# A change to a kernel

A Trainium2 kernel in raw Bass. Each change is traced through the code before it is run; then its result is given, and at the end why.

## The inputs

From the reference program:

~~~python
D_MODEL = 1024
BATCH = 1
SEQ = 128
DEPTH = 1
DEC_BATCH = 1
DEC_SEQ = 1024
PAST_LEN = 128
GRID_W = 64
SSD_EXPAND = 2
D_SSD = SSD_EXPAND * D_MODEL
SSD_HEADDIM = 64
SSD_HEADS = D_SSD // SSD_HEADDIM
SSD_GROUPS = 8
D_STATE = 128
D_CONV = 5
SSD_CHUNK = 128
CONV_DIM = D_SSD + 2 * SSD_GROUPS * D_STATE
HGRN_HEADS = 8
HGRN_KDIM = 128
HGRN_FDIM = HGRN_HEADS * HGRN_KDIM
HGRN_WIDTH = D_MODEL
HGRN_VDIM = HGRN_WIDTH // HGRN_HEADS
HGRN_CHUNK = 16
N_BRANCHES = 2
IN_COLS = CONV_DIM + D_SSD + 2 * SSD_HEADS + HGRN_FDIM + 2 * HGRN_FDIM + 2 * HGRN_WIDTH + N_BRANCHES * D_MODEL
FFN_HIDDEN = ((8 * D_MODEL + 767) // 768) * 256
RMS_EPS = 1e-6
kernel_name = "hybrid_ssd_hgrn2_diffusion_step"
_drawn_inputs = setup_inputs
def setup_inputs(seed: int = 0) -> dict:
    key = jax.random.key(seed)
    ks = jax.random.split(key, 26)
    f32 = jnp.float32
    def nrm(k, shape, scale):
        return jax.random.normal(k, shape, f32) * scale
    dt0 = jnp.exp(jax.random.uniform(ks[13], (DEPTH, 2, SSD_HEADS), f32, math.log(1e-3), math.log(1e-1)))
    return {
        "x_prompt": nrm(ks[0], (BATCH, SEQ, D_MODEL), 1.0),
        "x_sample": nrm(ks[1], (DEC_BATCH, DEC_SEQ, D_MODEL), 1.0),
        "c": nrm(ks[2], (DEC_BATCH, D_MODEL), 1.0),
        "state_ssm": nrm(ks[3], (DEC_BATCH, DEPTH, 2, SSD_HEADS, SSD_HEADDIM, D_STATE), 0.3),
        "state_hgrn": nrm(ks[4], (DEC_BATCH, DEPTH, 2, HGRN_HEADS, HGRN_KDIM, HGRN_VDIM), 0.5),
        "c_ctx": nrm(ks[5], (D_MODEL,), 1.0),
        "norm_mix_w": 1.0 + nrm(ks[6], (DEPTH, D_MODEL), 0.02),
        "norm_ffn_w": 1.0 + nrm(ks[7], (DEPTH, D_MODEL), 0.02),
        "ada_w": nrm(ks[8], (DEPTH, D_MODEL, 6 * D_MODEL), 0.5 * D_MODEL ** -0.5),
        "ada_b": nrm(ks[9], (DEPTH, 6 * D_MODEL), 0.02),
        "w_in": nrm(ks[10], (DEPTH, D_MODEL, IN_COLS), D_MODEL ** -0.5),
        "ssd_conv_w": nrm(ks[11], (DEPTH, D_CONV, CONV_DIM), D_CONV ** -0.5),
        "ssd_conv_b": nrm(ks[12], (DEPTH, CONV_DIM), 0.02),
        "ssd_dt_bias": dt0 + jnp.log(-jnp.expm1(-dt0)),
        "ssd_a_log": jnp.log(jax.random.uniform(ks[14], (DEPTH, 2, SSD_HEADS), f32, 1.0, 16.0)),
        "ssd_d": 1.0 + nrm(ks[15], (DEPTH, SSD_HEADS), 0.1),
        "ssd_norm_w": 1.0 + nrm(ks[16], (DEPTH, D_SSD), 0.02),
        "hgrn_lower_bounds": nrm(ks[17], (DEPTH, 2, HGRN_FDIM), 1.0),
        "hgrn_norm_w": 1.0 + nrm(ks[18], (DEPTH, HGRN_WIDTH), 0.02),
        "w_ssd_out": nrm(ks[19], (DEPTH, D_SSD, D_MODEL), D_SSD ** -0.5),
        "w_hgrn_out": nrm(ks[20], (DEPTH, HGRN_WIDTH, D_MODEL), HGRN_WIDTH ** -0.5),
        "w_out": nrm(ks[21], (DEPTH, D_MODEL, D_MODEL), D_MODEL ** -0.5),
        "ffn_w1": nrm(ks[22], (DEPTH, D_MODEL, FFN_HIDDEN), D_MODEL ** -0.5),
        "ffn_w3": nrm(ks[23], (DEPTH, D_MODEL, FFN_HIDDEN), D_MODEL ** -0.5),
        "ffn_w2": nrm(ks[24], (DEPTH, FFN_HIDDEN, D_MODEL), FFN_HIDDEN ** -0.5),
        "norm_final_w": 1.0 + nrm(ks[25], (D_MODEL,), 0.02),
    }
def setup_inputs(seed=0):
    import zlib
    import numpy as np
    out = dict(_drawn_inputs(seed))
    spreads = {}
    factors = {'state_hgrn': 29.103,
     'norm_ffn_w': 8.0,
     'ssd_d': 8.0,
     'ssd_norm_w': 22.465,
     'hgrn_norm_w': 34.855,
     'norm_final_w': 7.698}
    for name, (base, spread) in spreads.items():
        noise = np.random.default_rng([zlib.crc32(name.encode()), seed]).standard_normal(out[name].shape)
        drawn = base * np.exp(spread * noise) if base else spread * noise
        out[name] = jnp.asarray(drawn.astype(out[name].dtype))
    for name, factor in factors.items():
        out[name] = (out[name] * factor).astype(out[name].dtype)
    return out
~~~

## The kernel

This version passes the check below. Parts that the changes do not touch are left out, as marked.

~~~python
from contextlib import ExitStack
import concourse.bass as bass
from concourse import mybir
F32 = mybir.dt.float32
F32R = mybir.dt.float32r
BF16 = mybir.dt.bfloat16
U8 = mybir.dt.uint8
ALU = mybir.AluOpType
ACT = mybir.ActivationFunctionType
P = 128
D = 1024
KT = D // P
CTX = 128
T = 1152
NC = T // P
NB = 3
BW = T // NB
CB = BW // P
GRID = 64
G = 8
HPG = 4
HD = 64
GW = HPG * HD
TAPS = 5
# ... lines 25 to 27 left out
COL_Q, COL_FF, COL_FB, COL_I, COL_G, COL_GATE = 6208, 7232, 8256, 9280, 10304, 11328
# ... lines 29 to 34 left out
SLOTS = 18
EDGE = 9
LEVELS = 7
# ... lines 38 to 44 stand in the diff
    return [i for i in (2 * slot, 2 * slot + 1) if 0 <= i < NSTEP]
# ... lines 46 to 49 left out
class Count:
    def __init__(self, sem, per_round=0, before=0):
        self.sem, self.per, self.before = sem, per_round, before
    def at(self, g, n):
        return n if g is None else g * self.per + (self.before + n)
class Chain:
    def __init__(self, sem, per_round=0, before=0):
        self.sem, self.per, self.before, self.n, self.g = sem, per_round, before, 0, 0
    def round(self, g):
        self.g, self.n = g, 0
    def add(self, ins):
        self.n += 1
        ins.then_inc(self.sem, 1)
        return ins
    def wait(self, eng):
        if self.n > 0:
            eng.wait_ge(self.sem, self.g * self.per + (self.before + self.n))
# ... lines 67 to 73 left out
def chunk(c):
# ... lines 75 to 83 stand in the diff
    with ExitStack() as ctx:
        def sb(name, shape, dt=F32, stack=ctx):
            return stack.enter_context(nc.sbuf_tensor(name, shape, dt))
        def sem(name):
            return ctx.enter_context(nc.semaphore(name))
        mem = {}
        cst = sb("cst", [P, K_W])
        vec = sb("vec", [P, V_END])
        mod = sb("mod", [P, 48, 2])
        raw = [sb(f"raw{i}", [P, KT, P]) for i in range(2)]
# ... lines 94 to 99 stand in the diff
            return x_prompt[0] if c == 0 else x_sample[0, (c - 1) * P:c * P, :]
# ... lines 101 to 106 left out
        with ExitStack() as keep_h:
            masks = sb("masks", [P, LEVELS, P], U8, keep_h)
# ... lines 109 to 120 left out
    cst, masks, vec, mod, banks, ident = m["cst"], m["masks"], m["vec"], m["mod"], m["banks"], m["ident"]
# ... lines 122 to 139 left out
    masks_in, masks_ok = sem("masks_in"), sem("masks_ok")
# ... lines 141 to 345 left out
def mixers(nc, scope, sb, sem, m):
    cst, masks, vec, raw, banks = m["cst"], m["masks"], m["vec"], m["raw"], m["banks"]
# ... lines 348 to 356 stand in the diff
    th = [sb(f"th{i}", [P, BW], F32, scope) for i in range(2)]
    x_t = sb("x_t", [P, 2, T], F32, scope)
    z_t = sb("z_t", [P, 2, T], F32, scope)
    b_t = sb("b_t", [P, T], F32, scope)
    c_t = sb("c_t", [P, T], F32, scope)
    fg = sb("fg", [P, 2, T], F32, scope)
    f_t, g_t = fg[:, 0, :], fg[:, 1, :]
    kq = sb("kq", [P, 4, T], F32, scope)
    kf_t, qb_t, qf_t, kb_t = (kq[:, i, :] for i in range(4))
# ... lines 366 to 381 stand in the diff
    hdec = sb("hdec", [P, 2, NC], F32, scope)
    between = kq[:, 1:3, :].rearrange("p a n -> p (a n)")
# ... lines 384 to 397 stand in the diff
        k_sum = kt_all[:, 0:T]
# ... lines 399 to 402 left out
        at = [sb(f"at{i}", [P, BW], F32, hgrn_scope) for i in range(NB)]
    decays, off = [fg[:, :, :], d_two], 0
    for n in (4, 8, 16, 32, 64):
# ... lines 406 to 418 stand in the diff
    th_ok = Count(sem("th_ok"), 8 * NB, 6 * NB)
    gate_stored = [sem("gate_stored0"), sem("gate_stored1")]
    v_turned, v_kept = sem("v_turned"), sem("v_kept")
    dt_act, dt_dve, dt_turned, dt_kept = sem("dt_act"), sem("dt_dve"), sem("dt_turned"), sem("dt_kept")
    f_log, f_lnk, fk_ready = sem("f_log"), sem("f_lnk"), sem("fk_ready")
# ... lines 424 to 437 stand in the diff
    ms_read = sem("ms_read")
    rstd_ok, y_final, y_stored, so_stored = sem("rstd_ok"), sem("y_final"), sem("y_stored"), sem("so_stored")
    hs_loaded, decay_ok = sem("hs_loaded"), Count(sem("decay_ok"), 2)
    up_ready = Count(sem("up_ready"), LEVELS * NB)
    ka_ready = Count(sem("ka_ready"), LEVELS * NB)
    kt_ready, kt_kept = Count(sem("kt_ready"), 6), Count(sem("kt_kept"), 6)
    kc_ready, kc_used = Count(sem("kc_ready"), 6), Count(sem("kc_used"), 6)
    lv_ready, lv_used = Count(sem("lv_ready"), NSTEP), Count(sem("lv_used"), NSTEP)
    merge_clear = sem("merge_clear")
    o_ready, o_kept = Count(sem("o_ready"), NB), Count(sem("o_kept"), NB)
    hms_ready, hms_kept = Count(sem("hms_ready"), NB), Count(sem("hms_kept"), NB, before=1)
# ... lines 449 to 466 left out
    A_COLS = [(COL_FF, P), (COL_FB, P), (COL_Q, P), (COL_G, P), (COL_GATE, P), (COL_I, P)]
    B_COLS = [(COL_Z, GW), (COL_B, P), (COL_C, P), (COL_X, GW), (COL_X + P, GW), (COL_Z + P, GW)]
    with nc.Block() as block:
        @block.sync
        def _(sp):
            def load(g, t, col, width=P):
                i, _, n = tile(g, t)
# ... lines 474 to 483 stand in the diff
                sp.dma_start(dst.rearrange("t p n -> p t n"), x_t[:, :, :]).then_inc(y_stored, 16)
# ... lines 485 to 488 left out
            def store_h(g):
                sp.wait_ge(kc_used.sem, kc_used.at(g, 6))
# ... lines 491 to 494 left out
            sp.dma_start(cols[:, 0:1], m["ssd_dt_bias"][0].rearrange("d (h a) -> (d h) a", a=1)
# ... lines 496 to 518 stand in the diff
            store_h(g)
# ... lines 520 to 525 left out
            sp.wait_ge(y_stored, 16 * G)
            sp.wait_ge(so_stored, 32 * G)
            sp.wait_ge(soh_stored, 32 * (G + 1))
            sp.wait_ge(o_stored, 16 * (G + 1))
# ... lines 530 to 532 left out
        def _(pe):
            def project(g, t, b, hb, cols_n=P):
# ... lines 535 to 541 left out
                for k in range(KT):
                    for j, (w, h) in enumerate(((w_hi, h_hi), (w_hi, h_lo), (w_lo, h_hi))):
# ... lines 544 to 557 stand in the diff
                    pe.wait_ge(st_loaded, (g + 1) * 32)
                    for j in range(4):
                        last = pe.transpose(S[3][:, j * P:(j + 1) * P], st_in[:, j, :], ident)
# ... lines 561 to 598 stand in the diff
                    pe.wait_ge(xp_ready.sem, xp_ready.at(g, NA1P + c + 1))
                    if c > 0:
# ... lines 601 to 607 stand in the diff
# ... lines 608 to 645 left out
            def hgrn(g, k):
# ... lines 647 to 705 left out
                if k == O_SLOT + 1:
                    for b in range(NB):
# ... lines 708 to 714 stand in the diff
            pe.wait_ge(dt_dve, DT_DVE)
            pe.wait_ge(dt_act, DT_ACT)
            for a, src in enumerate((dt_d, dt_e, dt_b)):
                for c in range(NC):
# ... lines 719 to 728 stand in the diff
                for k in slots:
                    project(g, k // NB, k % NB, k % NB)
                    ssd(g, k)
                    if k >= SLOTS - 2:
                        turn_v(g, k - (SLOTS - 2))
            early, late = range(0, EDGE), range(EDGE, SLOTS)
# ... lines 735 to 751 left out
        def _(act):
            ch = act_s
            def wait(count, g, n):
                act.wait_ge(count.sem, count.at(g, n))
# ... lines 756 to 823 left out
            def keep_v(g, b):
                bank = (S[5], S[2], S[5])[b]
                act.wait_ge(v_turned, g * NB + (b + 1))
                act.activation(v_tok[:, b * CB:(b + 1) * CB, :].rearrange("p c t -> p (c t)"), bank[:, 0:BW],
                               ACT.Copy).then_inc(v_kept, 1)
# ... lines 829 to 836 left out
            def ssd(g, k):
                if k == 1:
# ... lines 839 to 870 stand in the diff
                    wait(yt_made, g, CB * (b + 1))
                    if b == 0:
                        wait(y_ready, g, NC)
                    else:
                        wait(ms_ready, g, b)
# ... lines 876 to 882 stand in the diff
# ... lines 883 to 885 left out
                act.activation(rstd, rstd, ACT.Exp, scale=-0.5).then_inc(rstd_ok, 1)
# ... lines 887 to 964 left out
            for b in range(NB):
# ... lines 966 to 972 left out
                act.activation(dt_v[0:64, blk(b)], banks[ui][0:64, 0:BW], ACT.Identity,
                               bias=cols[:, 0:1]).then_inc(bank_free[ui], 1)
# ... lines 975 to 977 left out
            def dt_step(out, in_, f, **kw):
                dt.add(act.activation(out, in_, f, **kw))
                dt.wait(act)
            dt_step(cols[:, 2:3], cols[:, 1:2], ACT.Exp)
            dt_step(dt_a[0:64, :], dt_v[0:64, :], ACT.Abs)
            dt_step(dt_a[0:64, :], dt_a[0:64, :], ACT.Exp, scale=-1.0)
            dt_step(dt_a[0:64, :], dt_a[0:64, :], ACT.Ln, bias=cst[0:64, K_1:K_1 + 1])
            act.wait_ge(dt_dve, 2)
            dt_step(dt_d[0:64, :], dt_d[0:64, :], ACT.Ln)
            act.wait_ge(dt_dve, 14)
            dt_step(dt_e[0:64, :], dt_e[0:64, :], ACT.Exp)
            dt_step(dt_b[0:64, :], cum, ACT.Exp)
            assert dt.n == DT_ACT, dt.n
            for k in range(SLOTS):
                if k > 0 and (k - 1) // NB in CONV_TILES:
# ... lines 993 to 998 left out
            flat = tok[:, :, :, :].rearrange("p a c r -> p (a c r)")
# ... lines 1000 to 1008 stand in the diff
# ... lines 1009 to 1018 left out
                    if k % NB == 0:
                        high(g, 6 + k // NB + 1)
            early, late = range(0, EDGE), range(EDGE, SLOTS)
            ch.round(0)
            stage_a(0, early, None)
            with act.Fori(0, G - 1) as g:
                ch.g = g
                stage_a(g, late, None)
# ... lines 1027 to 1053 left out
        def _(dve):
            ch = dve_s
            def wait(count, g, n):
                dve.wait_ge(count.sem, count.at(g, n))
# ... lines 1058 to 1061 left out
            def low(g, t, width=P):
                i, _, n = tile(g, t)
                dve.wait_ge(w_high.sem, n + 1)
                dve.tensor_tensor(w_lo[i][:, :, 0:width], raw[i][:, :, 0:width],
                                  w_hi[i][:, :, 0:width].bitcast(F32), ALU.subtract).then_inc(w_split.sem, 1)
            def b_dest(k):
                t, b = b_tile(k)
                return (z_t[:, 0, blk(b)], b_t[:, blk(b)], c_t[:, blk(b)],
                        x_t[:, 0, blk(b)], x_t[:, 1, blk(b)], z_t[:, 1, blk(b)])[t]
# ... lines 1071 to 1078 stand in the diff
                t, b = b_tile(k)
# ... lines 1080 to 1101 left out
            def ssd(g, k):
# ... lines 1103 to 1121 left out
                if 7 <= k < 7 + NC:
# ... lines 1123 to 1141 left out
                    ins.then_inc(y_made.sem, 1)
                if 8 <= k < 8 + NC:
# ... lines 1144 to 1150 left out
                    dve.tensor_tensor(x_t[:, :, chunk(c)], x_t[:, :, chunk(c)], z_t[:, :, chunk(c)],
# ... lines 1152 to 1162 stand in the diff
                for e in range(2):
                    ins = dve.scalar_tensor_tensor(x_t[:, e, :], x_t[:, e, :], vec_g[:, 2 + e:3 + e], rstd,
# ... lines 1165 to 1167 left out
                ins.then_inc(y_final, 1)
# ... lines 1169 to 1259 left out
            def stage_a(g, slots):
                for k in slots:
                    ssd(g, k)
                    decay(g, k)
                    a_evac(g, k)
                    if k % NB == 1:
                        low(g, k // NB + 1)
# ... lines 1267 to 1279 stand in the diff
            dt.add(dve.tensor_scalar(dt_d[r, :], dt_c[r, :], 2.0 ** -60, None, ALU.max))
            dt.add(dve.tensor_scalar(cols[:, 3:4], cols[:, 2:3], -1.0, None, ALU.mult))
# ... lines 1282 to 1287 stand in the diff
                dt.add(dve.tensor_tensor_scan(back(cum, b, 32, 64), reset[32:64, :], back(dt_b, b, 32, 64), 0.0,
                                              ALU.mult, ALU.add))
            dve.wait_ge(dt_act, 5)
            dt.wait(dve)
            dt.add(dve.tensor_tensor(dt_d[r, :], dt_d[r, :], dt_v[r, :], ALU.min))
            dt.wait(dve)
            dt.add(dve.tensor_tensor(dt_d[r, :], dt_d[r, :], cum, ALU.subtract))
            for lo, hi, at_col in ((0, 32, P - 1), (32, 64, 0)):
                cv = cum[lo:hi, :].rearrange("p (c t) -> p c t", t=P)
                ev = dt_e[lo:hi, :].rearrange("p (c t) -> p c t", t=P)
# ... lines 1298 to 1306 stand in the diff
                ev = dt_b[lo:hi, :].rearrange("p (c t) -> p c t", t=P)[:, :, at_col:at_col + 1]
                iv = cst[lo:hi, K_ID:K_ID + 64].rearrange("p (a r) -> p a r", a=1)
                ov = v_tok[lo:hi, :, :].rearrange("p c t -> p (c t)")[:, 0:NC * 64].rearrange(
                    "p (c r) -> p c r", r=64)
                dt.add(dve.tensor_tensor(ov, iv.broadcast_to([32, NC, 64]), ev.broadcast_to([32, NC, 64]),
# ... lines 1312 to 1354 left out
        def _(pool):
            def wait(count, g, n):
                pool.wait_ge(count.sem, count.at(g, n))
            def some(v, i, n):
                cut = slice(i, i + n) if isinstance(i, int) else bass.ds(i, n)
                return v[(slice(None),) * (len(v.shape) - 1) + (cut,)]
            def gather_taps(g):
                t4 = vec[:, 0:V_CONVB + 32].rearrange("p (k t) -> p k t", t=32)
                for i, (at_col, n) in enumerate(((g + 16, 1), (g + 24, 1), (g * 2, 2))):
                    last = pool.tensor_copy(taps[:, i:i + n, :].rearrange("p t k -> p k t"), some(t4, at_col, n))
                last.then_inc(taps_ok, 1)
            def gather_group(g):
                pool.wait_ge(o_final, g + 1)
                for a in range(3):
                    src = tok[:, a, :, :].rearrange("p c (d h) -> p c d h", d=2)
                    dst = tok_g[:, a, :, :].rearrange("p c (d h) -> p c d h", d=2)
                    for d in range(2):
                        pool.tensor_copy(dst[:, :, d, :], some(src[:, :, d, :], g * 4, 4))
                src = dec[:, :, :].rearrange("p c (d h) -> p c d h", d=2)
                dst = dec_g[:, :, :].rearrange("p c (d h) -> p c d h", d=2)
                for d in range(2):
# ... lines 1376 to 1387 stand in the diff
                                          w.rearrange("p (h a) -> p h a", a=1).broadcast_to([P, HPG, HD]), ALU.mult)
            def ssd(g, k):
                if k == 0:
                    gather_group(g)
                if 1 <= k < 1 + NA1P:
                    p = k - 1
                    if p == 0:
                        pool.wait_ge(grp_ready, g + 1)
                    else:
# ... lines 1397 to 1416 stand in the diff
                    if lv == 0:
# ... lines 1418 to 1469 left out
    cst, mod, raw, banks, x_acc = m["cst"], m["mod"], m["raw"], m["banks"], m["x_acc"]
    ones, w_src = m["ones"], m["w_src"]
# ... lines 1472 to 1524 left out
            def load(name, i, s):
                I = it(name, i)
                sp.wait_ge(w_split, I * 2 + (s + 1))
                kt = KT
                if name == "s1":
                    src = w_src(m["w_ssd_out"][0, 0:D, :], i * 256 + s * P)
                elif name == "s2":
                    src = w_src(m["w_ssd_out"][0, D:2 * D, :], i * 256 + s * P)
                elif name == "h":
                    src = w_src(m["w_hgrn_out"][0], i * 256 + s * P)
                elif name == "o":
                    src = w_src(m["w_out"][0], i * 256 + s * P)
                elif name[0:2] == "up":
                    c0 = int(name[2]) * KT * P
                    src = w_src((m["ffn_w1"], m["ffn_w3"])[s][0], i * P + c0)
                else:
                    c = int(name[4])
                    kt = HCH[c]
                    src = w_src(m["ffn_w2"][0, c * D:c * D + kt * P, :], i * 256 + s * P)
                sp.dma_start(raw[s][:, 0:kt, :], src).then_inc(w_in[s], 16)
# ... lines 1545 to 1750 left out
                    def scaled(u):
                        b, k = divmod(u, KT)
                        dve.wait_ge(rstd_done, b + 1)
                        if u >= 3:
                            dve.wait_ge(parts, PARTS["up"] + u - 2)
                        for who, lo, hi in ranges(b):
                            last = dve.scalar_tensor_tensor(
                                gate[(b * KT + k) % 3][:, lo - b * BW:hi - b * BW], x_acc[:, k, lo:hi],
                                mod[:, 32 + k, who:who + 1], stage[b][:, lo - b * BW:hi - b * BW],
                                ALU.mult, ALU.mult)
                        last.then_inc(t_done, 1)
# ... lines 1762 to 1785 left out
def last_norm(nc, scope, sb, sem, m):
    cst, banks, x_acc, ident = m["cst"], m["banks"], m["x_acc"], m["ident"]
# ... lines 1788 to 1792 left out
    lns, rstds, scaled = sem("lns"), sem("rstds"), sem("scaled")
    stored = [sem(f"stored{i}") for i in range(3)]
    with nc.Block() as block:
# ... lines 1796 to 1831 left out
        def _(dve):
            dve.wait_ge(w_here, 16)
            for c in range(NC):
# ... lines 1835 to 1842 left out
                for j in range(2):
                    dve.scalar_tensor_tensor(out[c % 3][:, j * 512:(j + 1) * 512], banks[2 * (c % 4) + j][:, :],
                                             stat[:, c, 0:1], w_all[:, j * 512:(j + 1) * 512], ALU.mult,
                                             ALU.mult).then_inc(scaled, 1)
# ... lines 1847 to 1850 left out
def constants(np):
    cst = np.zeros((P, K_W), np.float32)
# ... lines 1853 to 1869 stand in the diff
    from concourse.bass_utils import run_bass_kernel_spmd
# ... lines 1871 to 1881 left out
~~~

## The check

Each version is built for the chip and then run in the instruction-level simulator with its race detector on. The run must end, and the outputs must be finite and agree with the reference within bounds. A version can fail by a data race, a semaphore race, a deadlock, NaN or inf, wrong values, a read of memory that it has not written, or a refusal by the build. The simulator fills memory that was never written with NaN and refuses most reads of bytes that still belong to an earlier tile.

## Change 1, to the kernel above

~~~diff
--- before.py
+++ after.py
@@ -38,7 +38,7 @@
 NSTEP = (LEVELS + 1) * NB
 TURNS = [("kf", 0), ("kb", 2), ("kf", 1), ("kb", 1), ("kf", 2), ("kb", 0)]
 TURN_SLOT, SUM_SLOT, O_SLOT = 12, 13, 15
-ACT_ROUND, DVE_ROUND, DT_ACT, DT_DVE = 10, 125, 7, 19
+ACT_ROUND, DVE_ROUND, DT_ACT, DT_DVE = 10, 143, 7, 17
 def level(i):
     return i // NB, i % NB
 def steps_in(slot):
@@ -75,9 +75,9 @@
     return slice(c * P, (c + 1) * P)
 def ranges(b):
     return [(0, 0, CTX), (1, CTX, BW)] if b == 0 else [(1, b * BW, (b + 1) * BW)]
-K_ID, K_ONE, K_RESET = 0, 128, 256
-K_FOLD, K_EPS, K_EPS4, K_1, K_W = 640, 704, 705, 706, 708
-def build(nc, cst_in, neg_in, masks_in, x_prompt, x_sample, c_in, state_ssm, state_hgrn, c_ctx, norm_mix_w, norm_ffn_w,
+K_ID, K_ONE = 0, 128
+K_FOLD, K_EPS, K_EPS4, K_1, K_W = 256, 288, 289, 290, 292
+def build(nc, cst_in, sides_in, masks_in, x_prompt, x_sample, c_in, state_ssm, state_hgrn, c_ctx, norm_mix_w, norm_ffn_w,
           ada_w, ada_b, w_in, ssd_conv_w, ssd_conv_b, ssd_dt_bias, ssd_a_log, ssd_d, ssd_norm_w, hgrn_norm_w,
           w_ssd_out, w_hgrn_out, w_out, ffn_w1, ffn_w3, ffn_w2, norm_final_w,
           y_prompt, y_sample, new_ssm, new_hgrn):
@@ -94,6 +94,7 @@
         banks = [ctx.enter_context(nc.psum_tensor(f"bank{i}", [P, 512], F32)) for i in range(8)]
         y_dram = nc.dram_tensor("y_scratch", [24, P, T], F32, kind="Internal").ap()
         gate_dram = nc.dram_tensor("gate_scratch", [16, P, T], F32, kind="Internal").ap()
+        cum_dram = nc.dram_tensor("cum_scratch", [G, NC, 2, HPG, P], F32, kind="Internal").ap()
         x_dram = nc.dram_tensor("x_scratch", [KT, P, T], F32, kind="Internal").ap()
         ident, ones = cst[:, K_ID:K_ID + P], cst[:, K_ONE:K_ONE + P]
         def x_rows(c):
@@ -348,9 +349,9 @@
     ident, ones = m["ident"], m["ones"]
     h_hi, h_lo, w_src = m["h_hi"], m["h_lo"], m["w_src"]
     w_in, y_dram, gate_dram = m["w_in"][0], m["y_dram"], m["gate_dram"]
+    cum_dram = m["cum_dram"]
     S = banks[2:8]
     LV_BANKS = (S[1], S[3], S[4], S[2], S[0], S[5])
-    reset = cst[:, K_RESET:K_RESET + BW]
     w_hi = [sb(f"w_hi{i}", [P, KT, P], F32R, scope) for i in range(2)]
     w_lo = [sb(f"w_lo{i}", [P, KT, P], F32R, scope) for i in range(2)]
     acc = [sb(f"acc{i}", [P, BW], F32, scope) for i in range(2)]
@@ -366,16 +367,15 @@
     q_t = sb("q_t", [P, T], F32, scope)
     s_t = sb("s_t", [P, T], F32, scope)
     v_tok = sb("v_tok", [P, NC, P], F32, scope)
-    cum_hl = sb("cum_hl", [P, T], F32R, scope)
     tok = sb("tok", [P, 3, NC, 64], F32, scope)
     dec = sb("dec", [P, NC, 64], F32, scope)
     tok_g = sb("tok_g", [P, 3, NC, 8], F32, scope)
     dec_g = sb("dec_g", [P, NC, 8], F32, scope)
-    sel = sb("sel", [P, 8, P], F32R, scope)
+    dts = sb("dts", [P, NC, 32], F32, scope)
+    dts_g = sb("dts_g", [P, NC, HPG], F32, scope)
     taps = sb("taps", [P, 4, TAPS + 1], F32, scope)
     vec_g = sb("vec_g", [P, 5], F32, scope)
-    id_bf = sb("id_bf", [P, P], BF16, scope)
-    neg_bf = [sb(f"neg_bf{d}", [P, P], BF16, scope) for d in range(2)]
+    sides = sb("sides", [P, 2, P], U8, scope)
     cols = sb("cols", [64, 4], F32, scope)
     st_in = sb("st_in", [P, 4, P], F32, scope)
     so_h = sb("so_h", [P, 2, P], F32, scope)
@@ -384,14 +384,13 @@
     s_b = between[:, 0:(NC - 1) * GW].rearrange("p (c n) -> p c n", n=GW)
     s_f = between[:, (NC - 1) * GW:NC * GW]
     with ExitStack() as ssd_scope:
-        xb = [sb(f"xb{i}", [P, 512], F32, ssd_scope) for i in range(4)]
+        xb = sb("xb", [P, NC, BW], F32, ssd_scope)
         xp = sb("xp", [P, 2, GW], F32, ssd_scope)
         t_off = sb("t_off", [P, 512], F32, ssd_scope)
         y_tok = t_off[:, 0:GW]
-        me = sb("me", [P, 2048], F32, ssd_scope)
-        mm = me[:, 0:1024].rearrange("p (e n) -> p e n", e=2)
-        ex = me[:, 1024:2048]
-        rstd = me[:, 2048 - T:2048]
+        mm = sb("mm", [P, 2, 512], F32, ssd_scope)
+        cumb = sb("cumb", [P, 3, 8 * P], F32, ssd_scope)
+        rstd = cumb[:, :, :].rearrange("p a n -> p (a n)")[:, 0:T]
     with ExitStack() as hgrn_scope:
         kt_all = sb("kt_all", [P, 4 * BW], F32, hgrn_scope)
         ktok = [kt_all[:, i * BW:(i + 1) * BW] for i in range(4)]
@@ -406,13 +405,14 @@
         decays.append(fg[:, :, off:off + T // n])
         off += T // n
     decays.append(hdec[:, :, :])
+    reset = acc[1][:, :]
     dt_v, dt_a, dt_b, dt_c, dt_d, dt_e = f_t, g_t, kf_t, kb_t, q_t, s_t
     cum = x_t[0:64, 0, :]
     w_landed = m["w_landed"]
     w_high, w_split = Count(sem("w_high"), TILES_GROUP), Count(sem("w_split"), TILES_GROUP)
     unit_done = Count(sem("unit_done"), UNITS_GROUP)
     bank_free = [sem("bank_free0"), sem("bank_free1")]
-    cols_in, cols_ok, bf_ok = sem("cols_in"), sem("cols_ok"), sem("bf_ok")
+    cols_in, sides_ok, reset_ok = sem("cols_in"), sem("sides_ok"), sem("reset_ok")
     taps_ok = sem("taps_ok")
     silu_done = Count(sem("silu_done"), 4 * NB, 4 * NB)
     tap_done = Count(sem("tap_done"), 4 * NB, 4 * NB)
@@ -424,14 +424,15 @@
     q_ready = sem("q_ready")
     act_s = Chain(sem("act_step"), ACT_ROUND)
     dve_s = Chain(sem("dve_step"), DVE_ROUND)
-    NTR, NA1, NA1P = 1 + 7 + NC, 7, 4
+    NTR, NA1P = 1 + NC, 4
     st_loaded = sem("st_loaded")
     tr_ready, tr_kept = Count(sem("tr_ready"), NTR), Count(sem("tr_kept"), NTR)
-    grp_ready, sel_ready = sem("grp_ready"), sem("sel_ready")
+    grp_ready = sem("grp_ready")
     xp_ready = Count(sem("xp_ready"), NA1P + NC)
     ctb_ready, ctb_used = Count(sem("ctb_ready"), NA1P), Count(sem("ctb_used"), NA1P)
-    arg_ready, exp_ready = Count(sem("arg_ready"), NC), Count(sem("exp_ready"), NC)
-    sum_ready, m_ready = Count(sem("sum_ready"), NC), Count(sem("m_ready"), NC)
+    cum_done, cum_stored, cum_in = sem("cum_done"), sem("cum_stored"), [sem(f"cum_in{i}") for i in range(3)]
+    cb_ready, exp_ready = Count(sem("cb_ready"), NC), Count(sem("exp_ready"), NC)
+    m_ready = Count(sem("m_ready"), NC)
     y_ready, y_made = Count(sem("y_ready"), NC), Count(sem("y_made"), NC)
     yt_ready, yt_made = Count(sem("yt_ready"), NC), Count(sem("yt_made"), NC)
     sq_ready, ms_ready = Count(sem("sq_ready"), NB), Count(sem("ms_ready"), NB)
@@ -474,10 +475,22 @@
                 if not (g is None and t < 2):
                     sp.wait_ge(w_split.sem, n - 1)
                 sp.dma_start(raw[i][:, :, 0:width], w_src(w_in, col, width)).then_inc(w_landed[i], 16)
-            def stage_a(g, tiles):
-                for t in tiles:
-                    base, step = A_COLS[t]
-                    load(g, t, g * step + base)
+            def load_a(g, t):
+                base, step = A_COLS[t]
+                load(g, t, g * step + base)
+            def load_cum(g, c):
+                if c >= 3:
+                    sp.wait_ge(m_ready.sem, m_ready.at(g, c - 2))
+                src = cum_dram[g:g + 1, c] if isinstance(g, int) else cum_dram[bass.ds(g, 1), c]
+                sp.dma_start(cumb[:, c % 3, :], src.rearrange("a d h t -> a (d h t)").broadcast_to([P, 8 * P])
+                             ).then_inc(cum_in[c % 3], 16)
+            def stage_a(g):
+                for t in (2, 3, 4):
+                    load_a(g, t)
+                load_cum(g, 3)
+                load_a(g, 5)
+                for c in (4, 5, 6):
+                    load_cum(g, c)
             def stores(g, last):
                 sp.wait_ge(y_final, g + 1)
                 dst = y_dram[2 * g:2 * g + 2] if isinstance(g, int) else y_dram[bass.ds(g * 2, 2)]
@@ -496,23 +509,40 @@
                          ).then_inc(cols_in, 16)
             sp.dma_start(cols[:, 1:2], m["ssd_a_log"][0].rearrange("d (h a) -> (d h) a", a=1)
                          ).then_inc(cols_in, 16)
-            sp.dma_start(acc[0][:, 0:2 * P], m["neg_in"].rearrange("p d i -> p (d i)")).then_inc(cols_in, 16)
+            sp.dma_start(acc[0][:, 0:2 * P], m["sides_in"].rearrange("p d i -> p (d i)")).then_inc(cols_in, 16)
             for t, (col, _) in enumerate(PRO_COLS):
+                if t == 4:
+                    sp.wait_ge(cum_done, 1)
+                    for d in range(2):
+                        for c in range(NC):
+                            sp.dma_start(cum_dram[:, c, d], cum[32 * d:32 * d + 32, chunk(c)]).then_inc(cum_stored, 16)
                 if t >= 2:
                     load(None, t, col)
-            early, late = range(0, EDGE // NB), range(EDGE // NB, 6)
-            stage_a(0, early)
+            sp.wait_ge(cum_stored, 16 * 2 * NC)
+            for c in range(3):
+                load_cum(0, c)
+            load_a(0, 0)
+            load_a(0, 1)
             with sp.Fori(0, G - 1) as g:
-                stage_a(g, late)
+                stage_a(g)
                 for t, (base, step) in enumerate(B_COLS):
+                    if t == 1:
+                        load_cum(g, 7)
+                        load_cum(g, 8)
                     if t == 3:
                         stores(g, False)
+                        for c in range(3):
+                            load_cum(g + 1, c)
                     load(g, 6 + t, g * step + (base + step))
+                load_a(g + 1, 0)
+                load_a(g + 1, 1)
                 store_h(g)
-                stage_a(g + 1, early)
             g = G - 1
-            stage_a(g, late)
+            stage_a(g)
             for t in range(8):
+                if t == 1:
+                    load_cum(g, 7)
+                    load_cum(g, 8)
                 if t == 4:
                     stores(g, True)
                 load(g, 6 + t, COL_GATE + D + t * P)
@@ -544,14 +574,10 @@
                         last = pe.matmul(out, w[i][:, k, 0:cols_n], h[:, k, blk(hb)],
                                          start=(k == 0 and j == 0), stop=(k == KT - 1 and j == 2))
                 last.then_inc(unit_done.sem, 1)
-            def turn_xb(c, bank, with_cb):
+            def turn_xb(c, bank):
                 for e in range(2):
-                    last = pe.transpose(bank[:, e * P:(e + 1) * P], x_t[:, e, chunk(c)], ident)
-                last = pe.transpose(bank[:, GW:GW + P], b_t[:, chunk(c)], ident)
-                if with_cb:
-                    last = pe.matmul(bank[:, GW + P:GW + 2 * P], b_t[:, chunk(c)], c_t[:, chunk(c)],
-                                     start=True, stop=True)
-                return last
+                    pe.transpose(bank[:, e * P:(e + 1) * P], x_t[:, e, chunk(c)], ident)
+                return pe.transpose(bank[:, GW:GW + P], b_t[:, chunk(c)], ident)
             def ssd(g, k):
                 if k == 0:
                     pe.wait_ge(hms_kept.sem, hms_kept.at(g, 0))
@@ -561,38 +587,27 @@
                     last.then_inc(tr_ready.sem, 1)
                 if k < NB:
                     pe.wait_ge(silu_done.sem, silu_done.at(g, k - 2))
-                if k < NA1P:
+                if k < 5:
                     if k > 0:
                         pe.wait_ge(tr_kept.sem, tr_kept.at(g, 2 * k + 1))
-                    turn_xb(8 - 2 * k, S[0], False).then_inc(tr_ready.sem, 1)
-                    if k < 3:
-                        turn_xb(7 - 2 * k, S[1], False).then_inc(tr_ready.sem, 1)
+                    turn_xb(8 - 2 * k, S[0]).then_inc(tr_ready.sem, 1)
+                    if k < 4:
+                        turn_xb(7 - 2 * k, S[1]).then_inc(tr_ready.sem, 1)
                 if 2 <= k < 2 + NA1P:
                     p = k - 2
                     pe.wait_ge(xp_ready.sem, xp_ready.at(g, p + 1))
                     if p > 0:
                         pe.wait_ge(ctb_used.sem, ctb_used.at(g, p))
                     for j in range(2 if p < 3 else 1):
-                        last = pe.matmul(S[2][:, j * GW:(j + 1) * GW], xb[2 * (p % 2) + j][:, GW:GW + P],
+                        last = pe.matmul(S[2][:, j * GW:(j + 1) * GW], xb[:, 8 - 2 * p - j, GW:GW + P],
                                          xp[:, j, :], start=True, stop=True)
                     last.then_inc(ctb_ready.sem, 1)
                 if 4 <= k < 4 + NC:
                     c = k - 4
-                    pe.wait_ge(tr_kept.sem, tr_kept.at(g, 8 + c))
-                    turn_xb(c, S[0], True).then_inc(tr_ready.sem, 1)
-                    if c > 0:
-                        pe.wait_ge(exp_ready.sem, exp_ready.at(g, c))
-                    else:
-                        pe.wait_ge(sel_ready, g + 1)
-                    for d in range(2):
-                        pe.matmul(S[3 + d][:, :].rearrange("p (h i) -> p h i", i=P), id_bf[:, :],
-                                  neg_bf[d][:, :].rearrange("p (a i) -> p a i", a=1).broadcast_to([P, HPG, P]),
-                                  start=True, stop=False, skip_group_check=True)
-                        for h in range(HPG):
-                            last = pe.matmul(S[3 + d][:, h * P:(h + 1) * P], sel[:, d * HPG + h, :],
-                                             cum_hl[:, chunk(c)], start=False, stop=(h == HPG - 1),
-                                             skip_group_check=True)
-                    last.then_inc(arg_ready.sem, 1)
+                    if c >= 2:
+                        pe.wait_ge(m_ready.sem, m_ready.at(g, c - 1))
+                    pe.matmul(S[3 + c % 2][:, 0:P], b_t[:, chunk(c)], c_t[:, chunk(c)], start=True,
+                              stop=True).then_inc(cb_ready.sem, 1)
                 if 6 <= k < 6 + NC:
                     c = k - 6
                     pe.wait_ge(m_ready.sem, m_ready.at(g, c + 1))
@@ -601,7 +616,7 @@
                         pe.wait_ge(y_made.sem, y_made.at(g, c))
                     else:
                         pe.wait_ge(ctb_used.sem, ctb_used.at(g, NA1P))
-                    x, bt = xb[c % 4], xb[c % 4][:, GW:GW + P]
+                    x, bt = xb[:, c, :], xb[:, c, GW:GW + P]
                     for h in range(HPG):
                         last = pe.matmul(S[2][:, h * HD:(h + 1) * HD], mm[:, c % 2, h * P:(h + 1) * P],
                                          x[:, h * HD:(h + 1) * HD], start=True, stop=True)
@@ -708,7 +723,6 @@
                         pe.wait_ge(o_kept.sem, o_kept.at(g, b + 1))
                         pe.matmul(S[b][:, 0:BW], ones, ktok[b], start=True,
                                   stop=True).then_inc(hms_ready.sem, 1)
-            pe.wait_ge(bf_ok, 3)
             for t in range(TILES_BEFORE):
                 for b in range(NB):
                     project(None, t, b, b if t == 0 else NB - 1 - b, 64 if t == 0 else P)
@@ -719,10 +733,12 @@
                     i = a * NC + c
                     pe.transpose(S[i // 8][:, (i % 8) * 64:(i % 8 + 1) * 64], src[0:64, chunk(c)],
                                  ident[0:64, 0:64])
+            for c in range(NC):
+                pe.matmul(S[4][:, c * 32:(c + 1) * 32], dt_c[0:64, chunk(c)], cst[0:64, K_FOLD:K_FOLD + 32],
+                          start=True, stop=True)
             flat = v_tok[0:64, :, :].rearrange("p c t -> p (c t)")
-            for j in range(2):
-                last = pe.matmul(S[4 + j][:, 0:288], ones[0:64, :], flat[:, j * 288:(j + 1) * 288],
-                                 start=True, stop=True)
+            pe.matmul(S[3][:, 192:480], ones[0:64, :], flat[:, 0:288], start=True, stop=True)
+            last = pe.matmul(S[5][:, 0:288], ones[0:64, :], flat[:, 288:576], start=True, stop=True)
             last.then_inc(dt_turned, 1)
             pe.wait_ge(dt_kept, 1)
             def stage_a(g, slots):
@@ -839,32 +855,19 @@
                     wait(tr_ready, g, 1)
                     act.activation(s_f[:, :], S[3][:, 0:GW], ACT.Copy)
                     act.activation(s_b[:, NC - 2, :], S[3][:, GW:2 * GW], ACT.Copy).then_inc(tr_kept.sem, 1)
-                if 1 <= k < 1 + NA1P:
+                if 1 <= k < 6:
                     p = k - 1
-                    if p >= 2:
-                        wait(ctb_ready, g, p - 1)
-                    for j in range(2 if p < 3 else 1):
+                    for j in range(2 if p < 4 else 1):
                         wait(tr_ready, g, 2 + 2 * p + j)
-                        act.activation(xb[2 * (p % 2) + j][:, 0:BW], S[j][:, 0:BW],
-                                       ACT.Copy).then_inc(tr_kept.sem, 1)
-                if 5 <= k < 5 + NC:
-                    c = k - 5
-                    wait(tr_ready, g, 9 + c)
-                    if c < 4:
-                        wait(ctb_ready, g, 3 if c < 2 else 4)
-                    else:
-                        wait(y_ready, g, c - 3)
-                    act.activation(xb[c % 4][:, :], S[0][:, :], ACT.Copy).then_inc(tr_kept.sem, 1)
-                    wait(arg_ready, g, c + 1)
+                        act.activation(xb[:, 8 - 2 * p - j, :], S[j][:, 0:BW], ACT.Copy).then_inc(tr_kept.sem, 1)
+                if 4 <= k < 4 + NC:
+                    c = k - 4
+                    act.wait_ge(cum_in[c % 3], g * 48 + 16 * (c // 3 + 1))
                     if c == 0:
                         act.wait_ge(grp_ready, g + 1)
-                    else:
-                        wait(sum_ready, g, c)
-                    for d in range(2):
-                        for h in range(HPG):
-                            o = d * 512 + h * P
-                            last = act.activation(ex[:, o:o + P], S[3 + d][:, h * P:(h + 1) * P], ACT.Exp,
-                                                  bias=tok_g[:, 0, c, d * HPG + h:d * HPG + h + 1])
+                    for r in range(8):
+                        e = cumb[:, c % 3, r * P:(r + 1) * P]
+                        last = act.activation(e, e, ACT.Exp, bias=tok_g[:, 0, c, r:r + 1])
                     last.then_inc(exp_ready.sem, 1)
                 if k >= SLOTS - NB:
                     b = k - (SLOTS - NB)
@@ -876,7 +879,7 @@
                     act.activation(mm[:, :, 0:BW], x_t[:, :, blk(b)], ACT.Square).then_inc(sq_ready.sem, 1)
             def keep_ms(g, b):
                 if b == 0:
-                    wait(sum_ready, g, NC)
+                    wait(m_ready, g, NC)
                 wait(ms_ready, g, b + 1)
                 act.activation(rstd[:, blk(b)], (S[3], S[4], S[0])[b][:, 0:BW], ACT.Copy).then_inc(ms_read, 1)
             def ssd_rstd(g):
@@ -1000,9 +1003,10 @@
             for i in range(4):
                 n = min(512, 3 * NC * 64 - i * 512)
                 act.activation(flat[:, i * 512:i * 512 + n], S[i][:, 0:n], ACT.Copy)
+            act.activation(dts[:, :, :].rearrange("p c r -> p (c r)"), S[4][:, 0:288], ACT.Copy)
             flat = dec[:, :, :].rearrange("p c r -> p (c r)")
-            for i in range(2):
-                last = act.activation(flat[:, i * 288:(i + 1) * 288], S[4 + i][:, 0:288], ACT.Copy)
+            act.activation(flat[:, 0:288], S[3][:, 192:480], ACT.Copy)
+            last = act.activation(flat[:, 288:576], S[5][:, 0:288], ACT.Copy)
             last.then_inc(dt_kept, 1)
             def stage_b(g):
                 for k in range(SLOTS):
@@ -1071,8 +1075,8 @@
             def conv_silu(g, k):
                 ui = b_unit(g, k)[0]
                 wait(th_ok, g, k + (0 if g is None else 2 * NB) + 1)
-                if k == 3 * NB and g is not None:
-                    dve.wait_ge(y_stored, g * 16 + 16)
+                if k == 3 * NB:
+                    dve.wait_ge(cum_stored, 16 * 2 * NC) if g is None else dve.wait_ge(y_stored, g * 16 + 16)
                 dve.scalar_tensor_tensor(b_dest(k), th[ui][:, :], 1.0, acc[ui][:, :], ALU.add,
                                          ALU.mult).then_inc(silu_done.sem, 1)
             def b_evac(g, k):
@@ -1152,11 +1156,22 @@
                                       ALU.mult).then_inc(yt_made.sem, 1)
                 if 5 <= k < 5 + NC:
                     c = k - 5
-                    wait(sum_ready, g, c + 1)
-                    wait(tr_kept, g, 9 + c)
-                    v = mm[:, c % 2, :].rearrange("p (h i) -> p h i", i=P)
-                    cb = xb[c % 4][:, GW + P:GW + 2 * P].rearrange("p (a i) -> p a i", a=1).broadcast_to([P, HPG, P])
-                    dve.tensor_tensor(v, v, cb, ALU.mult).then_inc(m_ready.sem, 1)
+                    wait(exp_ready, g, c + 1)
+                    if c > 1:
+                        wait(y_ready, g, c - 1)
+                    v = cumb[:, c % 3, :].rearrange("p (d h i) -> p d h i", d=2, i=P)
+                    side = [sides[:, a:a + 1, :].broadcast_to([P, HPG, P]) for a in range(2)]
+                    both = dts_g[:, c, :].rearrange("p (h a) -> p h a", a=1).broadcast_to([P, HPG, P])
+                    dve.sem_inc(merge_clear, 1)
+                    ch.add(dve.copy_predicated(v[:, 0], side[0], v[:, 1]))
+                    ch.wait(dve)
+                    dve.sem_inc(merge_clear, 1)
+                    ch.add(dve.copy_predicated(v[:, 0], side[1], both))
+                    ch.wait(dve)
+                    wait(cb_ready, g, c + 1)
+                    cb = S[3 + c % 2][:, 0:P].rearrange("p (a i) -> p a i", a=1).broadcast_to([P, HPG, P])
+                    dve.tensor_tensor(mm[:, c % 2, :].rearrange("p (h i) -> p h i", i=P), v[:, 0], cb,
+                                      ALU.mult).then_inc(m_ready.sem, 1)
             def ssd_norm(g):
                 dve.wait_ge(rstd_ok, g + 1)
                 wait(yt_made, g, NC)
@@ -1267,13 +1282,15 @@
                     if k == SLOTS - 1:
                         start_levels(g)
             dve.wait_ge(cols_in, 48)
-            for src, dst in ((ident, id_bf), (acc[0][:, 0:P], neg_bf[0]), (acc[0][:, P:2 * P], neg_bf[1])):
-                dve.tensor_copy(dst[:, :], src).then_inc(bf_ok, 1)
+            dve.tensor_copy(sides[:, :, :].rearrange("p d i -> p (d i)"), acc[0][:, 0:2 * P]).then_inc(sides_ok, 1)
             dve.sem_inc(o_final, 1)
             low(None, 0, 64)
             low(None, 1)
             dt = Chain(dt_dve)
             r = slice(0, 64)
+            dve.memset(reset, 1.0).then_inc(reset_ok, 1)
+            dve.wait_ge(reset_ok, 1)
+            dve.memset(reset[:, 0::P], 0.0).then_inc(reset_ok, 1)
             dve.wait_ge(dt_act, 4)
             dt.add(dve.scalar_tensor_tensor(dt_c[r, :], dt_v[r, :], 0.0, dt_a[r, :], ALU.max, ALU.add))
             dt.wait(dve)
@@ -1282,6 +1299,7 @@
             dt.wait(dve)
             dt.add(dve.tensor_scalar(dt_b[r, :], dt_c[r, :], cols[:, 3:4], None, ALU.mult))
             dt.wait(dve)
+            dve.wait_ge(reset_ok, 2)
             for b in range(NB):
                 dt.add(dve.tensor_tensor_scan(cum[0:32, blk(b)], reset[0:32, :], dt_b[0:32, blk(b)], 0.0,
                                               ALU.mult, ALU.add))
@@ -1298,9 +1316,7 @@
                 dt.add(dve.tensor_tensor(ev, cv[:, :, at_col:at_col + 1].broadcast_to([32, NC, P]), cv,
                                          ALU.subtract))
             assert dt.n == 14, dt.n
-            dt.add(dve.tensor_copy(cum_hl[0:64, :], cum))
-            dt.wait(dve)
-            dt.add(dve.tensor_tensor(cum_hl[64:128, :], cum, cum_hl[0:64, :].bitcast(F32), ALU.subtract))
+            dve.sem_inc(cum_done, 1)
             dve.wait_ge(dt_act, 7)
             dt.add(dve.tensor_tensor(dt_e[r, :], dt_e[r, :], dt_c[r, :], ALU.mult))
             for lo, hi, at_col in ((0, 32, P - 1), (32, 64, 0)):
@@ -1376,12 +1392,8 @@
                     pool.tensor_copy(dst[:, :, d, :], some(src[:, :, d, :], g * 4, 4))
                 pool.tensor_copy(vec_g[:, 0:2], some(vec[:, V_D:V_D + 16], g * 2, 2))
                 pool.tensor_copy(vec_g[:, 2:4], some(vec[:, V_SSDN:V_SSDN + 16], g * 2, 2))
+                pool.tensor_copy(dts_g[:, :, :], some(dts[:, :, :], g * 4, 4))
                 pool.tensor_copy(vec_g[:, 4:5], some(vec[:, V_HGRN:V_HGRN + 8], g, 1)).then_inc(grp_ready, 1)
-                for d in range(2):
-                    iv = some(cst[:, K_FOLD + 32 * d:K_FOLD + 32 * d + 32], g * 4, 4).rearrange(
-                        "p (h a) -> p h a", a=1)
-                    last = pool.tensor_copy(sel[:, 4 * d:4 * d + 4, :], iv.broadcast_to([P, HPG, P]))
-                last.then_inc(sel_ready, 1)
             def scaled(out, x, w):
                 return pool.tensor_tensor(out.rearrange("p (h c) -> p h c", c=HD),
                                           x.rearrange("p (h c) -> p h c", c=HD),
@@ -1397,20 +1409,17 @@
                         wait(ctb_ready, g, p)
                     wait(tr_kept, g, 3 + 2 * p if p < 3 else 8)
                     for j in range(2 if p < 3 else 1):
-                        ins = scaled(xp[:, j, :], xb[2 * (p % 2) + j][:, 0:GW], tok_g[:, 1, 8 - 2 * p - j, 4:8])
+                        ins = scaled(xp[:, j, :], xb[:, 8 - 2 * p - j, 0:GW], tok_g[:, 1, 8 - 2 * p - j, 4:8])
                     ins.then_inc(xp_ready.sem, 1)
                 if 5 <= k < 5 + NC:
                     c = k - 5
-                    wait(tr_kept, g, 9 + c)
                     if c == 0:
+                        wait(tr_kept, g, NTR)
                         wait(ctb_ready, g, NA1P)
-                        scaled(t_off[:, GW:2 * GW], xb[0][:, 0:GW], tok_g[:, 1, 0, 4:8])
+                        scaled(t_off[:, GW:2 * GW], xb[:, 0, 0:GW], tok_g[:, 1, 0, 4:8])
                     elif c > 1:
                         wait(y_ready, g, c - 1)
-                    scaled(xp[:, c % 2, :], xb[c % 4][:, 0:GW], tok_g[:, 1, c, 0:4]).then_inc(xp_ready.sem, 1)
-                    wait(exp_ready, g, c + 1)
-                    pool.tensor_tensor(mm[:, c % 2, :], ex[:, 0:512], ex[:, 512:1024],
-                                       ALU.add).then_inc(sum_ready.sem, 1)
+                    scaled(xp[:, c % 2, :], xb[:, c, 0:GW], tok_g[:, 1, c, 0:4]).then_inc(xp_ready.sem, 1)
             def hgrn(g, k):
                 for i in steps_in(k):
                     lv, b = level(i)
@@ -1853,17 +1862,16 @@
     i = np.arange(P)
     cst[:, K_ID:K_ID + P] = np.eye(P)
     cst[:, K_ONE:K_ONE + P] = 1
-    cst[:, K_RESET:K_RESET + BW] = np.arange(BW)[None, :] % P != 0
     apart = i[:, None] ^ i[None, :]
     masks = np.zeros((P, LEVELS, P), np.float32)
     for lv in range(LEVELS):
         masks[:, lv] = (apart >= 1 << lv) & (apart < 2 << lv)
-    neg = np.zeros((P, 2, P), np.float32)
-    neg[:, 0] = np.where(i[None, :] >= i[:, None], 0, -1e30)
-    neg[:, 1] = np.where(i[None, :] <= i[:, None], 0, -1e30)
-    cst[:, K_FOLD:K_FOLD + 64] = i[:, None] % 64 == np.arange(64)[None, :]
+    sides = np.zeros((P, 2, P), np.float32)
+    sides[:, 0] = i[None, :] < i[:, None]
+    sides[:, 1] = i[None, :] == i[:, None]
+    cst[:, K_FOLD:K_FOLD + 32] = i[:, None] % 32 == np.arange(32)[None, :]
     cst[:, K_EPS], cst[:, K_EPS4], cst[:, K_1] = EPS, 4 * EPS, 1
-    return cst, neg, masks
+    return cst, sides, masks
 def kernel(**inputs):
     import numpy as np
     import concourse.bacc as bacc
~~~

### Trace

1. Hunks in order.
- Constants: `DVE_ROUND` 125→143, `DT_DVE` 19→17; `K_RESET` goes, `K_FOLD` narrows to 32 columns.
- `neg_in`→`sides_in`; new DRAM `cum_dram`.
- SBUF: `cum_hl`, `sel`, `id_bf`, `neg_bf` go; `dts`, `dts_g`, `sides` come.
- SSD scope: `xb` [P,9,384], separate `mm`, `cumb` [P,3,1024] with `rstd` over it; `reset` becomes `acc[1]`.
- Semaphores: `NTR` 10; `cum_done`, `cum_stored`, `cum_in[3]`, `cb_ready`, `sides_ok`, `reset_ok`.
- SP: `load_cum`, 18 stores of `cum`, tile loads reordered.
- PE: no argument matmuls; CB goes to S[3]/S[4]; dt fold in S[4].
- ACT: exp in place in `cumb`. DVE: two predicated copies and a multiply. Pool: no add.
- `constants`: `sides`, narrower fold.

2. Chain counts. The removed `cum_hl` copy and subtract are 2 dt steps: 19−2=17. `assert dt.n == 14` lies before them and still holds. The new `ch.add` calls are 2 per chunk over 9 chunks: 125+18=143. Both agree.

3. `reset`. The old table was 0 at columns divisible by 128, else 1. `memset(reset, 1.0)`, a wait for 1, then `reset[:, 0::P]` to 0 and `wait_ge(reset_ok, 2)` before the scans give the same table. Can another engine write `acc[1]` first? The printed ACT prologue reaches its conv slots only after `wait_ge(dt_dve, 14)`, past all scans. The writers themselves are left out; nothing printed writes it earlier. `sides` is copied from `acc[0]` after `cols_in` 48. No printed wait uses `sides_ok`, but DVE, which the Trainium skill calls strict FIFO, completes many later counted steps before slot 5 reads `sides`.

4. Storing `cum`. Is it complete at `dve.sem_inc(cum_done, 1)`? A sequencer increment does not mark completion, but `dt.wait(dve)` after the scans already waited for all six, and nothing later writes `cum`. SP stores 2·9 pieces, each 32×128; row 32d+4g+h matches `[g,c,d,h]`. The destination is `[8,4,128]` against `[32,128]`: equal element counts; the Trainium skill does not say whether the builder wants equal shapes. SP waits for 18·16=288 before the first reload, and DVE waits for 288 at `k == 3*NB` before writing `x_t[:,0]`, where `cum` lives. At t=4 SP waits for `cum_done`; tiles 0–3 are already issued and the dt chain needs only tile 0 and, by queue order, tile 1. No cycle.

5. `dts`. `dt_c[0:64]` times the fold `i % 32` gives dt_forward+dt_backward per head. S[4] takes 9·32=288 columns. Transposes fill S[3] columns 0–191; `dec` halves go to S[3] 192–479 and S[5] 0–287. The bank's `start=True` clears bits, not data. ACT copies exactly these spans after `dt_turned`. `dts_g` is gathered before the `grp_ready` increment; ACT waits for that at c=0 and DVE follows through `exp_ready`.

6. `xb` counts. PE increments `tr_ready`: state is 1, then chunks 8,7 are 2,3; 6,5 are 4,5; and so on to chunk 0 as 10 = `NTR`. ACT waits for 2+2p+j, the same order. Before reusing S[0], PE slot k waits for `tr_kept` 2k+1: 3, 5, 7, 9. Pool waits for 3, 5, 7, 8; 8 is chunk 2, which is its p=3 operand. At c=0 Pool waits for 10, so all chunks exist.

7. `cumb` rotation. Load c≥3 waits for `m_ready` c−2, so c=3 waits for chunk 0's multiply, c=8 for chunk 5's. ACT waits for g·48+16·(c//3+1); three loads of 16 per buffer make 48 a round. Can two loads feed one count? Each next load follows DVE's read, itself after ACT's wait. Next-round loads 0–2 follow `stores`, after `y_final`, when `rstd` has been read. `keep_ms` waits for `m_ready` NC before writing `rstd`.

8. Deadlock by SP order. Tile 4's load needs tile 2's split, DVE slot 4; `load_cum(3)` needs DVE slot 5, and ACT uses it at slot 7. Tile 5 needs DVE slot 7; then chunks 4, 5, 6 (the last needs `m_ready` 4, DVE slot 8, used at ACT slot 10). Tile 6 needs DVE slot 10, whose chunk 5 is already loaded; chunks 7, 8 follow, used at ACT slots 11, 12. Tile 7 needs slot 13, whose chunk 8 is already loaded. The last round has the same `t == 1` loads. Tile 2 leaves the early set for the top of the next SP trip; likely nothing closes a cycle.

9. DVE slot 5+c. `wait(exp_ready, c+1)`, then for c>1 `y_ready` c−1 frees `mm[c % 2]`. The first copy puts the backward half where i<j, the second puts `both` at i=j; each is followed by `ch.wait`. CB alternates S[3]/S[4] and PE waits for `m_ready` c−1 from c=2, so no bank is shared by a write and a read. The old sum had forward for i≥j and backward for i≤j: identical algebra.

10. Range. Formerly −1e30 entered before Exp. Now `act.activation(e, e, ACT.Exp, ...)` runs on every i. For forward i<j, the argument is cum_i−cum_j+ln dt, positive; A near 12 and dt near 0.1 over 128 rows give about 150, above 88, so inf can appear in `cumb`. Does it travel? `copy_predicated(v[:, 0], side[0], v[:, 1])` replaces exactly those elements, and backward is bounded there; backward's own overflow at i>j is never selected. The multiply sees only finite data. The check asks for finite outputs; a test of every intermediate would catch this. That remains the open risk.

11. Aliasing with the HGRN scope. `cumb` starts at 13824+2048+2048+4096=22016 bytes into the scope. Printed HGRN tensors are `kt_all` 6144 and `at` 4608; a few allocations are left out. Early next-round loads are safe if that scope ends below 22016. Likewise ACT now writes `xb[8]` at 12288–13823 from slot 0, after PE's `hms_kept`; the last HGRN readers there are left out. Neither shows an overlap in print.

12. Space. Scope growth is 13824; the others save about 9.6 KB, net about 4.2 KB. The total cannot be formed.

13. Weighing. Counts, copies, order and formulas close. The riskiest new access is the reload of `cumb` under ACT and DVE, closed by `sp.wait_ge(m_ready.sem, m_ready.at(g, c - 2))`. The leading possible fault is the discarded inf, then scope overlap. The forecast is a pass, with moderate confidence.

Verdict before the run: it passes the check (chance of passing: 62 in 100).

### Result

The version produced NaN or inf.

~~~text
NonfiniteError: dt.float32@cumb_set+384:[[3072, 128], [1, 128]]_acted has 1710 nonfinite elements, 10.43701171875%
~~~

## Trying a fix

Step 10 of the trace found this fault but discounted it. `cumb`+384 is `r` = 3 in buffer 0, forward head 3; 1710 of its 128×128 `_acted` elements are nonfinite. The check tests the Exp result itself, so the argument must be bounded before Exp, for both directions.

~~~diff
--- before.py
+++ after.py
@@ -433,4 +433,5 @@
     cum_done, cum_stored, cum_in = sem("cum_done"), sem("cum_stored"), [sem(f"cum_in{i}") for i in range(3)]
     cb_ready, exp_ready = Count(sem("cb_ready"), NC), Count(sem("exp_ready"), NC)
+    arg_ready = Count(sem("arg_ready"), NC)
     m_ready = Count(sem("m_ready"), NC)
     y_ready, y_made = Count(sem("y_ready"), NC), Count(sem("y_made"), NC)
@@ -863,11 +864,9 @@
                 if 4 <= k < 4 + NC:
                     c = k - 4
-                    act.wait_ge(cum_in[c % 3], g * 48 + 16 * (c // 3 + 1))
                     if c == 0:
                         act.wait_ge(grp_ready, g + 1)
-                    for r in range(8):
-                        e = cumb[:, c % 3, r * P:(r + 1) * P]
-                        last = act.activation(e, e, ACT.Exp, bias=tok_g[:, 0, c, r:r + 1])
-                    last.then_inc(exp_ready.sem, 1)
+                    wait(arg_ready, g, c + 1)
+                    e = cumb[:, c % 3, :]
+                    act.activation(e, e, ACT.Exp).then_inc(exp_ready.sem, 1)
                 if k >= SLOTS - NB:
                     b = k - (SLOTS - NB)
@@ -1155,4 +1154,13 @@
                     dve.tensor_tensor(x_t[:, :, chunk(c)], x_t[:, :, chunk(c)], z_t[:, :, chunk(c)],
                                       ALU.mult).then_inc(yt_made.sem, 1)
+                if 4 <= k < 4 + NC:
+                    c = k - 4
+                    dve.wait_ge(cum_in[c % 3], g * 48 + 16 * (c // 3 + 1))
+                    if c == 0:
+                        dve.wait_ge(grp_ready, g + 1)
+                    for r in range(8):
+                        e = cumb[:, c % 3, r * P:(r + 1) * P]
+                        last = dve.tensor_scalar(e, e, tok_g[:, 0, c, r:r + 1], 80.0, ALU.add, ALU.min)
+                    last.then_inc(arg_ready.sem, 1)
                 if 5 <= k < 5 + NC:
                     c = k - 5
~~~

DVE adds the bias and caps the argument at 80, so every Exp is finite; selected arguments lie far below the cap. DVE slot 4+c now needs load c: tile 5 waits for slot 7 and chunk 4 is used at slot 8, tile 6 for slot 10 and chunk 7 at slot 11, so no cycle shows. No chain count or space changes; one semaphore is added. Scope overlap and left-out waits remain the risks. Chance of passing: 66 in 100.

The patched version passed the check.

The pass confirms that capping the argument before Exp cures the fault for the check and that the new wait from DVE to ACT closes no cycle; the patched version was not run on a chip. By the code the cap changes only values that the predicated copies discard, so it serves the check rather than the result. In-place exponentials and predicated copies stay. Given up is the bias folded into the activation: DVE now adds it, and each Exp waits for DVE. ACT's `grp_ready` wait duplicates DVE's, so it adds no order.

## Why change 1 failed

The deciding rule is the check's own: a version fails by NaN or inf, and the run applies that to an intermediate, not to the outputs alone. Before the change, `neg_bf` added −1e30 ahead of Exp, so the masked side became 0. By the code, `copy_predicated(v[:, 0], side[0], v[:, 1])` overwrites forward i<j, and backward i>j is never selected, so no inf reaches the multiply.

On a chip. Only the checker objects to this; by the code and the pages no harm to the result on a chip follows (not run).

The trace in hindsight. Step 10 derived the fault, then dismissed it: "The check asks for finite outputs; a test of every intermediate would catch this." The first half is the check's own wording, but not the whole check: NaN or inf also stands in the list of failures without being limited to outputs. Treating finite outputs as enough was the false step. The estimate of about 150 against 88 was already decisive, and the removed `neg_bf` lines showed that the mask used to act before Exp.

Step 13 then ranked this near-certain overflow as a "possible fault" and forecast a pass.

The chain counts of step 2 and the load order of step 8 hold. The overlap doubt of step 11 rests on left-out lines; the patched version leaves the `xb` and `cumb` allocations as they were, and the check passed with them.

To carry over. When a mask moves from before an exponential to a select after it, look at the argument over the discarded side too. If it can overflow there and the check counts inf on the way, bound it before the exponential: an overflow that is later overwritten still fails.
